# A change to a kernel

A Trainium2 kernel in raw Bass. Each change is traced through the code before it is run; then its result is given, and at the end why.

## The inputs

From the reference program:

~~~python
D_MODEL = 2048
BATCH = 1
SEQ = 256
DEPTH = 2
MIX_WIDTH = D_MODEL
RWKV_WIDTH = MIX_WIDTH // 2
RWKV_HEAD = 64
RWKV_HEADS = RWKV_WIDTH // RWKV_HEAD
DECAY_LORA = 64
ICLR_LORA = 64
VRES_LORA = 32
GATE_LORA = 128
ATTN_WIDTH = MIX_WIDTH - RWKV_WIDTH
ATTN_HEAD = 128
ATTN_HEADS = ATTN_WIDTH // ATTN_HEAD
MOBA_BLOCK = 256
MOBA_TOPK = 3
QUERY_CHUNK = 16
ROPE_THETA = 10000.0
D_FF = 4 * D_MODEL
NORM_EPS = 1e-6
LNX_EPS = 64e-5
N_SHIFT = 3 * RWKV_WIDTH + DECAY_LORA + ICLR_LORA + GATE_LORA
N_IN = N_SHIFT + 3 * ATTN_WIDTH
kernel_name = 'hybrid_rwkv7_moba_sandwich'
_drawn_inputs = setup_inputs
def setup_inputs(seed: int = 0) -> dict:
    key = jax.random.key(seed)
    ks = iter(jax.random.split(key, 32))
    nrm = lambda shape, scale: jax.random.normal(next(ks), shape, jnp.float32) * scale
    gain = lambda shape: 1.0 + nrm(shape, 0.05)
    unif = lambda shape: jax.random.uniform(next(ks), shape, jnp.float32)
    L, Lv, C = DEPTH, DEPTH - 1, RWKV_WIDTH
    return {
        'x': nrm((BATCH, SEQ, D_MODEL), 1.0),
        'norm_mix_pre': gain((L, D_MODEL)),
        'norm_mix_post': gain((L, D_MODEL)),
        'norm_mlp_pre': gain((L, D_MODEL)),
        'norm_mlp_post': gain((L, D_MODEL)),
        'w_in': nrm((L, D_MODEL, N_IN), D_MODEL ** -0.5),
        'w_in_vres': nrm((Lv, D_MODEL, VRES_LORA), D_MODEL ** -0.5),
        'shift_mu': unif((L, N_SHIFT)),
        'shift_mu_vres': unif((Lv, VRES_LORA)),
        'decay_w0': nrm((L, C), 0.5),
        'decay_w2': nrm((L, DECAY_LORA, C), 0.5 * DECAY_LORA ** -0.5),
        'iclr_a0': nrm((L, C), 0.5),
        'iclr_a2': nrm((L, ICLR_LORA, C), 0.5 * ICLR_LORA ** -0.5),
        'vres_v0': nrm((Lv, C), 0.5),
        'vres_v2': nrm((Lv, VRES_LORA, C), 0.5 * VRES_LORA ** -0.5),
        'gate_g2': nrm((L, GATE_LORA, C), GATE_LORA ** -0.5),
        'k_k': 0.85 + nrm((L, C), 0.05),
        'k_a': gain((L, C)),
        'r_k': nrm((L, RWKV_HEADS, RWKV_HEAD), 0.1),
        'lnx_gain': gain((L, C)),
        'lnx_bias': nrm((L, C), 0.01),
        'w_out': nrm((L, MIX_WIDTH, D_MODEL), MIX_WIDTH ** -0.5),
        'w_up': nrm((L, D_MODEL, D_FF), D_MODEL ** -0.5),
        'w_down': nrm((L, D_FF, D_MODEL), D_FF ** -0.5),
    }
def setup_inputs(seed=0):
    import zlib
    import numpy as np
    out = dict(_drawn_inputs(seed))
    spreads = {}
    factors = {'k_k': 4.206, 'lnx_bias': 5.364}
    for name, (base, spread) in spreads.items():
        noise = np.random.default_rng([zlib.crc32(name.encode()), seed]).standard_normal(out[name].shape)
        drawn = base * np.exp(spread * noise) if base else spread * noise
        out[name] = __import__('jax').numpy.asarray(drawn.astype(out[name].dtype))
    for name, factor in factors.items():
        out[name] = (out[name] * factor).astype(out[name].dtype)
    return out
~~~

## The kernel

This version passes the check below. Parts that the changes do not touch are left out, as marked.

~~~python
from contextlib import ExitStack
import numpy as np
import concourse.bass as bass
from concourse import mybir
F32 = mybir.dt.float32
F32R = mybir.dt.float32r
I8 = mybir.dt.uint8
ALU = mybir.AluOpType
ACT = mybir.ActivationFunctionType
AX = mybir.AxisListType
P = 128
SEQ = 256
D = 2048
DEPTH = 2
# ... lines 15 to 21 left out
CHUNK = 64
NCH = SEQ // CHUNK
VRES = 32
DECAY_C = 0.5 * float(np.exp(-0.5))
SHIFT = DECAY_C * CHUNK
EPS = 1e-6
LNX_EPS = 64e-5
SCALE = P ** -0.5
LEVELS = 6
ROUND = 4
SK = 4
LEAD = 3
# ... lines 34 to 40 stand in the diff
    c = np.zeros((P, NCONST), np.float32)
    row, col = np.arange(P)[:, None], np.arange(P)[None, :]
    c[:, C_ID:C_ID + P] = row == col
    c[:, C_BLK:C_BLK + P] = row // HEAD == col // HEAD
    c[:, C_ONE:C_ONE + P] = 1
    same = row // CHUNK == col // CHUNK
    strict, incl = same & (row < col), same & (row <= col)
    c[:, C_GRAM:C_GRAM + 512] = np.concatenate([strict, incl, strict, incl], 1)
    tri = np.where(row <= col, 0, -1e30).T
    c[:, C_CAUS:C_CAUS + 384] = np.concatenate([tri, np.zeros((P, P)), tri], 1)
# ... lines 51 to 59 left out
    levels = np.zeros((P, LEVELS, 2, P // 2), np.float32)
    for l in range(LEVELS):
        b = 1 << l
        low = (row // (2 * b) == col // (2 * b)) & (row // b % 2 == 1) & (col // b % 2 == 0)
# ... lines 64 to 66 left out
def trunk(nc, consts, levels, x, norm_mix_pre, norm_mix_post, norm_mlp_pre, norm_mlp_post, w_in, w_in_vres,
          shift_mu, shift_mu_vres, decay_w0, decay_w2, iclr_a0, iclr_a2, vres_v0, vres_v2,
          gate_g2, k_k, k_a, r_k, lnx_gain, lnx_bias, w_out, w_up, w_down, out):
    with ExitStack() as ctx:
# ... lines 71 to 75 left out
        mb = [ctx.enter_context(nc.psum_tensor(f"mix_bank{i}", [P, 512], F32)) for i in range(4)]
# ... lines 77 to 86 left out
        drv = sb("drv", [P, DEPTH, NDRV])
        cst = sb("cst", [P, NCONST])
        lvl = sb("lvl", [P, LEVELS, 2, P // 2], I8)
# ... lines 90 to 92 left out
        sh = sb("sh", [P, 3, SEQ])
        rn = sb("rn", [P, SEQ])
        t1 = sb("t1", [P, SEQ])
        ldc = sb("ldc", [P, NCH, CHUNK + 1])
# ... lines 97 to 102 left out
        AR = sb("AR", [P, 2, 2, P])
# ... lines 104 to 109 left out
        St = sb("St", [P, NCH, P])
        yn = sb("yn", [P, 2, P])
        ysq = Rb
        yf = sb("yf", [P, SEQ])
        gs = sb("gs", [P, SEQ])
        small = sb("small", [P, 16])
        qr = sb("qr", [P, 2, SEQ])
        xs = sb("xs", [P, 2, SEQ])
        sm = sb("sm", [P, 384])
        vt = AKV
        Stmp = yf[:, 0:P]
# ... lines 121 to 123 left out
        X = yof[:, 3072:3584].rearrange("p (n t) -> p n t", n=4)
        pt = yof[:, 3584:3968]
        ident = cst[:, C_ID:C_ID + P]
        blk = cst[:, C_BLK:C_BLK + P]
        ones = cst[:, C_ONE:C_ONE + P]
        col_shift, col_nshift = cst[:, C_COL:C_COL + 1], cst[:, C_COL + 1:C_COL + 2]
        col_eps, col_lnx = cst[:, C_COL + 2:C_COL + 3], cst[:, C_COL + 3:C_COL + 4]
        dsh = yof[:, 3072:3072 + 3 * SEQ].rearrange("p (a b) -> p a b", b=SEQ)
        hp = cst[:, C_SCAN:C_SCAN + NCH * (CHUNK + 1)]
# ... lines 133 to 143 left out
        clears = sem("clears")
        prm_turned, prm_ready, drv_ready = sem("prm_turned"), sem("prm_ready"), sem("drv_ready")
# ... lines 146 to 149 left out
        h_f, h_hi, h_ready = sem("h_f"), sem("h_hi"), sem("h_ready")
        out_turned, out_copied, stored = sem("out_turned"), sem("out_copied"), sem("stored")
        l_diff, l_shift, l_tanh, l_ready = sem("l_diff"), sem("l_shift"), sem("l_tanh"), sem("l_ready")
        names = ["lw_in", "pair_done", "diffed", "shifted", "v_kept", "kk_sq", "lora_w", "lora_a", "lora_g", "lora_v",
                 "w_tanh", "a_tanh", "g_out", "v_tanh", "ld_ready", "cum_ready", "e_pos", "e_neg", "e_chunk",
                 "kf_ready", "k2_ready", "af_ready", "v_gate", "v_diff", "v_gated", "v_ready",
                 "t1_ready", "n2_sum", "n2_root", "n2_max", "n2_inv", "kk_ready", "b_ready", "scaled",
# ... lines 157 to 163 stand in the diff
        start = {}
        k = t = 0
        for l in range(DEPTH):
            for name, slots, tiles in (("lora", 4, 2), ("vres", l and 1, l and 1), ("pairs", 96, 48),
                                       ("out", 32, 16), ("mlp", 256, 128)):
                start[l, name] = (k, t)
                k, t = k + slots, t + tiles
# ... lines 171 to 178 left out
        def blocks(ap, lv, odd):
            dims = "p a" if len(ap.shape) == 3 else "p"
            ap = ap.rearrange(f"{dims} (n h b) -> {dims} n h b", h=2, b=1 << lv)
            return ap[:, :, :, odd, :] if dims == "p a" else ap[:, :, odd, :]
        def packed(ap, lv):
            dims = "p a" if len(ap.shape) == 3 else "p"
            return ap.rearrange(f"{dims} (n b) -> {dims} n b", b=1 << lv)
# ... lines 186 to 193 left out
        def _(sp):
# ... lines 195 to 212 left out
            sp.dma_start(cst[:, :], consts).then_inc(const_in, 16)
            for place, a, b in ((qr, 0, 4), (xs, 4, LEVELS)):
# ... lines 215 to 271 left out
            sp.wait_ge(out_copied, 8)
            for u in range(2):
                sp.dma_start(out[0, P * u:P * u + P, :],
                             yo[:, 8 * u:8 * u + 8, :].rearrange("p a b -> p (a b)")).then_inc(stored, 16)
            sp.wait_ge(stored, 32)
        @block.gpsimd
        def _(pool):
# ... lines 279 to 285 stand in the diff
                rows = [(MU, shift_mu[l], 26), (W0, decay_w0[l], 8), (A0, iclr_a0[l], 8), (KK, k_k[l], 8),
                        (KA, k_a[l], 8), (RK, r_k[l].rearrange("h d -> (h d)"), 8), (LG, lnx_gain[l], 8),
                        (LB, lnx_bias[l], 8)]
                if l:
                    rows.append((V0, vres_v0[l - 1], 8))
                for at, src, n in rows:
# ... lines 292 to 301 left out
                pool.dma_start(lw[0:64, 0, :], decay_w2[l][:, cols]).then_inc(e["lw_in"], 16)
                pool.dma_start(lw[64:128, 0, :], iclr_a2[l][:, cols]).then_inc(e["lw_in"], 16)
                pool.dma_start(lw[:, 1, :], gate_g2[l][:, cols]).then_inc(e["lw_in"], 16)
                if l:
                    pool.dma_start(lw[0:VRES, 2, :], vres_v2[l - 1][:, cols]).then_inc(e["lw_in"], 16)
            pair_weights(0, 0)
# ... lines 308 to 315 stand in the diff
                pool.wait_ge(e["pair_done"], n + 1)
                pool.wait_ge(tile_out, tiles)
                nc.gpsimd.tensor_tensor(dsh[:, 2, :], zt[:, 2, 0:SEQ], zt[:, 2, 1:SEQ + 1],
                                        ALU.subtract).then_inc(e["diffed"], 1)
                pool.wait_ge(e["lora_g"], n + 1)
                if l:
# ... lines 322 to 326 left out
                if l == 0:
                    pool.wait_ge(e["shifted"], 3 * n + 3)
                    nc.gpsimd.tensor_copy(vf[:, bass.ds(i, 1), :], sh[:, 2:3, :]).then_inc(e["v_kept"], 1)
            for l in range(DEPTH):
# ... lines 331 to 336 left out
                nc.gpsimd.memset(yof, 0.0).then_inc(clears, 1)
        @block.tensor
        def _(pe):
            mm, turned = nc.tensor.matmul, nc.tensor.transpose
            def tick(k, d, j, act, kt, b0, first, last):
# ... lines 342 to 346 left out
                for b in range(2):
                    cols = slice(256 * j + P * b, 256 * j + P * b + P)
                    if not last:
                        mm(bank[b0 + b][:, :], whi[r][:, cols], pair, start=first, stop=False)
                    m = mm(bank[b0 + b][:, 0:SEQ], wlo[r][:, cols], act[:, kt, 0, :], start=False, stop=False)
                    if last:
                        m = mm(bank[b0 + b][:, :], whi[r][:, cols], pair, start=False, stop=True)
# ... lines 354 to 377 left out
            def pre_norm(m, squares):
                for j in range(KT):
                    pe.wait_ge(squares, KT * m + j + 1)
                    mm(mb[0][:, 0:SEQ], ones, sh[:, j % 3, :], start=j == 0,
# ... lines 382 to 399 left out
            def mixer(l, i, n, tiles, fill):
                V = n + 1
                pe.wait_ge(e["pair_done"], V)
                pe.wait_ge(e["kk_sq"], V)
                mm(mb[3][:, 0:SEQ], blk, rn[:, :], start=True, stop=True).then_inc(e["n2_sum"], 1)
# ... lines 405 to 408 left out
                mm(mb[0][:, 0:SEQ], lw[0:64, 0, :], lact[0:64, 0, :], start=True, stop=True).then_inc(e["lora_w"], 1)
                mm(mb[1][:, 0:SEQ], lw[64:P, 0, :], lact[64:P, 0, :], start=True, stop=True).then_inc(e["lora_a"], 1)
                mm(mb[2][:, 0:SEQ], lw[:, 1, :], lact[:, 1, :], start=True, stop=True).then_inc(e["lora_g"], 1)
                fill(3)
                pe.wait_ge(e["n2_root"], V)
                if l:
                    mm(mb[3][:, 0:SEQ], lw[0:VRES, 2, :], lact[0:VRES, 2, :], start=True,
                       stop=True).then_inc(e["lora_v"], 1)
                fill(5)
# ... lines 418 to 420 left out
                mm(mb[3][:, SEQ:2 * SEQ], blk, t1[:, :], start=True, stop=True).then_inc(e["bonus_sum"], 1)
                fill(3)
# ... lines 423 to 427 left out
                for u in range(2):
                    for a, src in enumerate((btl[:, u, :], ktl[:, u, :], sh[:, 2, P * u:P * u + P])):
                        m = turned(mb[u][:, P * a:P * a + P], src, ident)
                    m.then_inc(e["turned"], 1)
                fill(2)
                for unit in range(4):
                    h, u = unit // 2, unit % 2
                    b = mb[(unit + 2) % 4]
                    if unit == 0:
                        pe.wait_ge(e["g_out"], V)
                    if unit == 1:
                        pe.wait_ge(e["bonus_ready"], V)
# ... lines 440 to 442 left out
                    ar = AR[hs, u, :, :].rearrange("p a b -> p (a b)")
                    mm(b[:, 0:256], ktl[hs, u, :], ar, start=True, stop=True)
                    mm(b[:, 256:512], btl[hs, u, :], ar, start=True, stop=True).then_inc(e["gram_sum"], 1)
                    fill(1 if unit < 3 else 2)
# ... lines 447 to 450 left out
                fill(1)
                for unit in range(4):
                    h, u = unit // 2, unit % 2
                    at = P * u + HEAD * h
                    m = mm(mb[3][:, at:at + HEAD], G[:, unit, 0, :], tm[:, u, 2, HEAD * h:HEAD * h + HEAD],
                           start=True, stop=True)
                m.then_inc(e["akv_sum"], 1)
                for lv in range(1, LEVELS):
                    for w in range(2):
                        pe.wait_ge(e["level_done"], 2 * LEVELS * n + (2 if lv == 1 else 2 * lv - 1 + w))
                        if lv == 1 and w == 0:
                            pe.wait_ge(e["akv_out"], V)
                        for unit in (2 * w, 2 * w + 1):
                            at = HEAD * (unit % 2)
                            m = mm(packed(mb[2 + w][:, at:at + HEAD], lv), G[:, unit, 2, :],
                                   blocks(TT[:, unit, 0, :], lv, 0), start=True, stop=True)
                        m.then_inc(e["x_sum"], 1)
                    fill(1)
                    for w in range(2):
                        pe.wait_ge(e["x_out"], 2 * (LEVELS - 1) * n + 2 * lv - 1 + w)
                        for unit in (2 * w, 2 * w + 1):
                            at = HEAD * (unit % 2)
                            if lv < LEVELS - 1:
                                mm(packed(mb[w][:, at:at + HEAD], lv), TT[:, unit, 1, :],
                                   blocks(X[:, unit, :], lv, 0), start=True, stop=True)
                            m = mm(packed(mb[w][:, P + at:P + at + HEAD], lv), X[:, unit, :],
                                   blocks(TT[:, unit, 1, :], lv, 1), start=True, stop=True)
                        m.then_inc(e["t_sum"], 1)
                    fill(1)
                wait_alone(pe, e["level_done"], 2 * LEVELS * (n + 1))
                for c in range(NCH):
                    u, rows = c // 2, slice(CHUNK * (c % 2), CHUNK * (c % 2) + CHUNK)
                    if c:
                        pe.wait_ge(e["s_out"], (NCH - 1) * n + c)
                        mm(mb[0][rows, 0:P], AR[:, u, 0, rows], St[:, c, :], start=True,
                           stop=True).then_inc(e["r_sum"], 1)
                        fill(1)
                        wait_alone(pe, e["r_out"], (NCH - 1) * n + c)
                    rhs = Rb if c else AKV
                    for h in range(2):
                        hs = slice(HEAD * h, HEAD * h + HEAD)
# ... lines 492 to 499 stand in the diff
                    if c < NCH - 1:
                        mm(mb[2][:, 0:P], tm[rows, u, 0, :], U[rows, u, :], start=True, stop=False)
                        mm(mb[2][:, 0:P], tm[rows, u, 1, :], tm[rows, u, 2, :], start=False,
                           stop=True).then_inc(e["s_sum"], 1)
                    if c % 2:
                        for h in range(2):
                            hs = slice(HEAD * h, HEAD * h + HEAD)
                            at = P * u + HEAD * h
                            mm(mb[3][:, at:at + HEAD], G[:, 2 * h + u, 1, :], tm[:, u, 2, hs], start=False,
                               stop=False, skip_group_check=True)
                            m = mm(mb[3][:, at:at + HEAD], G[:, 2 * h + u, 3, :], U[:, u, hs], start=False,
                                   stop=True, skip_group_check=True)
                        m.then_inc(e["y_sum"], 1)
                    if c == 0:
                        pe.wait_ge(e["roped"], V)
                        mm(mb[1][:, 0:P], qr[:, 0, 0:P], qr[:, 1, 0:P], start=True, stop=True)
                        mm(mb[1][:, P:3 * P], qr[:, 0, P:2 * P], qr[:, 1, :], start=True,
                           stop=True).then_inc(e["score_sum"], 1)
                    elif c < NCH - 1:
                        fill(1)
                pe.wait_ge(e["masked"], V)
                for u in range(2):
                    m = turned(mb[1][:, P * u:P * u + P], zt[:, 5, 1 + P * u:1 + P * u + P], ident)
                m.then_inc(e["va_turned"], 1)
                pe.wait_ge(e["probs"], V)
                for j in range(3):
                    m = turned(mb[2][:, P * j:P * j + P], sm[:, P * j:P * j + P], ident)
                m.then_inc(e["p_turned"], 1)
                fill(2)
                pe.wait_ge(e["va_out"], V)
# ... lines 530 to 536 stand in the diff
                m.then_inc(e["y_turned"], 1)
                fill(100)
            for l in range(DEPTH):
                if l == 0:
                    pe.wait_ge(x_ready, 8)
                    pre_norm(0, sq_x)
                k, t = start[l, "lora"]
                group(k, 0, t, hT, 2 * (1 - l), KT * 2 * l)
                if l:
# ... lines 546 to 550 left out
                    for kt in range(KT):
                        cols = slice(VRES * kt, VRES * kt + P)
                        pair = hT[:, kt, :, :].rearrange("p a b -> p (a b)")
                        if kt == 0:
                            mm(bank[2][:, :], whi[r][:, cols], pair, start=True, stop=False)
                        m = mm(bank[2][:, 0:SEQ], wlo[r][:, cols], hT[:, kt, 0, :], start=False, stop=False)
                        if kt:
                            m = mm(bank[2][:, :], whi[r][:, cols], pair, start=False, stop=kt == KT - 1)
# ... lines 559 to 562 left out
                def filler(ticks, end):
                    at = [0]
                    def fill(m):
                        ticks(at[0], min(end, at[0] + m))
                        at[0] = min(end, at[0] + m)
                    return fill
# ... lines 569 to 611 left out
        def _(act):
# ... lines 613 to 631 left out
            def squares(m, src, sem_in, n_in, sem_out, used):
                for j in range(KT):
# ... lines 634 to 636 left out
                    f(sh[:, j % 3, :], src[:, j, :], ACT.Square).then_inc(sem_out, 1)
            def x_norm(m):
                act.wait_ge(used_x, KT * (m + 1))
                f(t1[:, :], mb[0][:, 0:SEQ], ACT.Sqrt, bias=col_eps, scale=1.0 / D).then_inc(root_x, 1)
# ... lines 641 to 643 left out
            def y_norm(m, tiles):
                act.wait_ge(tile_out, tiles)
                for j in range(KT):
                    if KT * m + j >= 3:
                        act.wait_ge(used_y, KT * m + j - 2)
                    if j < 3:
                        act.wait_ge(used_x, KT * (m + 1))
                    f(sh[:, j % 3, :], yo[:, j, :], ACT.Square).then_inc(sq_y, 1)
                act.wait_ge(used_y, KT * (m + 1))
                f(rn[:, :], mb[0][:, 0:SEQ], ACT.Sqrt, bias=col_eps, scale=1.0 / D).then_inc(root_y, 1)
            def mixer(l, i, n, tiles, step, finish):
# ... lines 655 to 662 stand in the diff
                act.wait_ge(e["lora_w"], V)
                f(eN[:, :, :].rearrange("p a b -> p (a b)"), mb[0][:, 0:SEQ], ACT.Tanh, bias=half(HALF),
                  scale=0.5).then_inc(e["w_tanh"], 1)
                act.wait_ge(e["lora_a"], V)
                f(ta[:, :], mb[1][:, 0:SEQ], ACT.Tanh, bias=half(HALF + 8), scale=0.5).then_inc(e["a_tanh"], 1)
                if l:
                    act.wait_ge(e["lora_v"], V - PAIRS)
                    f(kf[:, :], mb[3][:, 0:SEQ], ACT.Tanh, bias=half(HALF + 16), scale=0.5).then_inc(e["v_tanh"], 1)
                act.wait_ge(e["cum_ready"], V)
                f(eP[:, :, :], cs[:, :, :], ACT.Exp, bias=col_shift).then_inc(e["e_pos"], 1)
                f(eN[:, :, :], cs[:, :, 1:], ACT.Exp, bias=col_nshift, scale=-1.0).then_inc(e["e_neg"], 1)
                f(eC[:, :], cs[:, :, CHUNK], ACT.Exp).then_inc(e["e_chunk"], 1)
                step(0)
                act.wait_ge(e["lora_g"], V)
                f(gs[:, :], mb[2][:, 0:SEQ], ACT.Copy).then_inc(e["g_out"], 1)
                step(1)
# ... lines 679 to 682 left out
                step(2)
                step(3)
                act.wait_ge(e["akv_sum"], V)
                f(AKV[:, :, :].rearrange("p a b -> p (a b)"), mb[3][:, 0:256], ACT.Copy).then_inc(e["akv_out"], 1)
                for lv in range(1, LEVELS):
                    for w in range(2):
                        act.wait_ge(e["x_sum"], 2 * (LEVELS - 1) * n + 2 * lv - 1 + w)
                        f(blocks(X[:, 2 * w:2 * w + 2, :], lv, 0),
                          packed(mb[2 + w][:, 0:P].rearrange("p (a b) -> p a b", a=2), lv),
                          ACT.Copy).then_inc(e["x_out"], 1)
                    if lv == 1:
                        finish(0)
                        step(4)
                    if lv == 2:
# ... lines 697 to 699 left out
                    if lv == 3:
                        step(5)
                    if lv == 4:
                        step(6)
                for c in range(NCH):
                    u, rows = c // 2, slice(CHUNK * (c % 2), CHUNK * (c % 2) + CHUNK)
                    act.wait_ge(e["u_sum"], NCH * n + c + 1)
                    f(U[rows, u, :], mb[0][rows, P:2 * P], ACT.Copy).then_inc(e["u_out"], 1)
# ... lines 708 to 719 stand in the diff
                f(pt, mb[2][:, 0:384], ACT.Copy).then_inc(e["p_out"], 1)
                act.wait_ge(e["y_cen"], V)
                f(ysq[:, :, :], yn[:, :, :], ACT.Square).then_inc(e["y_sq"], 1)
                act.wait_ge(e["y_var"], V)
                f(small[:, 4:8], small[:, 4:8], ACT.Sqrt, bias=col_lnx, scale=1.0 / HEAD).then_inc(e["y_root"], 1)
                step(9)
# ... lines 726 to 734 stand in the diff
            for j in range(KT):
                act.wait_ge(x_ready, j // 2 + 1)
                if j >= 3:
                    act.wait_ge(used_x, j - 2)
                f(sh[:, j % 3, :], xT[:, j, :], ACT.Square).then_inc(sq_x, 1)
            for l in range(DEPTH):
                x_norm(2 * l)
# ... lines 742 to 750 left out
                f(lact[:, 1, :], lact[:, 1, :], ACT.Tanh, scale=0.5).then_inc(l_tanh, 1)
# ... lines 752 to 755 left out
                def turn(i):
                    def finish(g):
                        halves(k + 11 + 4 * g, i * 3, t + 4 + 2 * g + i * 6, (2, 2, 0)[g + 1])
                    mixer(l, i, PAIRS * l + i, t + 4 + i * 6, lambda j: hi(k + 8 + j + LEAD, i * 3), finish)
                loop(act, PAIRS - 1, turn)
                def finish(g):
                    if g < 1:
                        halves(k + 95 + 4 * g, 0, t + 46 + 2 * g, 2)
                mixer(l, PAIRS - 1, PAIRS * l + PAIRS - 1, t + 46,
                      lambda j: hi(k + 92 + j + LEAD) if j < 10 else None, finish)
# ... lines 766 to 773 left out
                y_norm(2 * l, t + KT)
# ... lines 775 to 777 left out
                for q0, nq, last in runs(l):
                    def quarter(q):
                        qq = q + q0
                        def up_turn(i):
                            for g in range(2):
                                T = t + 2 * g + qq * 32 + i * 4
                                group(k + 4 * g, qq * 16 + i * 2, T, 2 * g)
                                for b in range(2):
                                    act.wait_ge(up_relu, 64 * l + 2 * g + b + 1 + qq * 16 + i * 4)
                                    f(mT[:, bass.ds(i * 4 + 2 * g + b, 1), 0, :],
                                      AR[:, b, :, :].rearrange("p a b -> p (a b)").unsqueeze(1),
# ... lines 789 to 797 left out
                y_norm(2 * l + 1, t + 8 * KT)
# ... lines 799 to 801 left out
        def _(dve):
            tt, ts, stt = nc.vector.tensor_tensor, nc.vector.tensor_scalar, nc.vector.scalar_tensor_tensor
            flat = lambda ap: ap.rearrange("p a b -> p (a b)")
            def lo(k, d=0):
# ... lines 806 to 809 left out
                tt(wlo[r][:, :], flat(raw[r][:, :, :]), whi[r][:, :].bitcast(F32), ALU.subtract).then_inc(lo_done, 1)
            def sums(tiles, b0, dest, n=2):
                for b in range(n):
                    dve.wait_ge(half_out, tiles + b + 1)
                    tt(dest(b), bank[b0 + b][:, 0:SEQ], xl[:, b, :], ALU.add).then_inc(tile_out, 1)
# ... lines 815 to 817 left out
            def x_norm(m, l, gain):
                dve.wait_ge(root_x, m + 1)
                nc.vector.reciprocal(t1[:, :], t1[:, :]).then_inc(inv_x, 1)
                dve.wait_ge(inv_x, m + 1)
                def rest(j):
                    dve.wait_ge(h_hi, KT * m + j + 1)
                    tt(hT[:, j, 1, :], yo[:, j, :], hT[:, j, 0, :].bitcast(F32), ALU.subtract).then_inc(h_ready, 1)
                for j in range(KT):
                    stt(yo[:, j, :], xT[:, j, :], gain(j), t1[:, :], ALU.mult, ALU.mult).then_inc(h_f, 1)
# ... lines 827 to 830 left out
            def y_norm(m, gain):
                dve.wait_ge(root_y, m + 1)
                nc.vector.reciprocal(rn[:, :], rn[:, :]).then_inc(inv_y, 1)
                dve.wait_ge(inv_y, m + 1)
                def add(j):
                    dve.wait_ge(scaled_y, KT * m + j + 1)
                    tt(xT[:, j, :], xT[:, j, :], yo[:, j, :], ALU.add).then_inc(step_y, 1)
                for j in range(KT):
                    stt(yo[:, j, :], yo[:, j, :], gain(j), rn[:, :], ALU.mult, ALU.mult).then_inc(scaled_y, 1)
                    if j:
                        add(j - 1)
                add(KT - 1)
                dve.wait_ge(step_y, KT * (m + 1))
            def gain(l, which):
                return lambda j: prm[:, 2, 64 * l + 16 * which + j:64 * l + 16 * which + j + 1]
            def mixer(l, i, n, tiles, step, finish):
                V = n + 1
                col = lambda c: prm[:, l, bass.ds(c + i, 1)]
                der = lambda c: drv[:, l, bass.ds(c + i, 1)]
                for m, j in enumerate((1, 0)):
# ... lines 851 to 856 stand in the diff
                dve.wait_ge(e["ld_ready"], V)
                nc.vector.tensor_tensor_scan(flat(cs[:, :, :]), hp, flat(ldc[:, :, :]), 0.0, ALU.mult,
                                             ALU.add).then_inc(e["cum_ready"], 1)
                dve.wait_ge(tile_out, tiles)
                dve.wait_ge(e["diffed"], 3 * n + 3)
                stt(sh[:, 2, :], dsh[:, 2, :], col(MU + PAIRS * 2), zt[:, 2, 1:], ALU.mult,
                    ALU.add).then_inc(e["shifted"], 1)
                if l:
                    dve.wait_ge(e["v_tanh"], V - PAIRS)
                    ts(kf[:, :], kf[:, :], 0.5, 0.5, ALU.mult, ALU.add).then_inc(e["v_gate"], 1)
                    dve.wait_ge(e["shifted"], 3 * n + 3)
                    tt(yf[:, :].unsqueeze(1), vf[:, bass.ds(i, 1), :], sh[:, 2:3, :],
# ... lines 869 to 871 left out
                    tt(yf[:, :], yf[:, :], kf[:, :], ALU.mult).then_inc(e["v_gated"], 1)
                    dve.wait_ge(e["v_gated"], V - PAIRS)
                    tt(sh[:, 2, :], sh[:, 2, :], yf[:, :], ALU.add).then_inc(e["v_ready"], 1)
                dve.wait_ge(e["a_tanh"], V)
                ts(kf[:, :], ta[:, :], der(HKA), der(OMKA), ALU.mult, ALU.add).then_inc(e["kf_ready"], 1)
                ts(ta[:, :], ta[:, :], -0.5, -0.5, ALU.mult, ALU.add).then_inc(e["af_ready"], 1)
                dve.wait_ge(e["kf_ready"], V)
                tt(kf[:, :], sh[:, 1, :], kf[:, :], ALU.mult).then_inc(e["k2_ready"], 1)
                dve.wait_ge(e["k2_ready"], V)
                stt(t1[:, :], sh[:, 0, :], col(RK), kf[:, :], ALU.mult, ALU.mult).then_inc(e["t1_ready"], 1)
                step(0)
                dve.wait_ge(e["n2_root"], V)
                ts(rn[:, :], rn[:, :], 1e-12, None, ALU.max).then_inc(e["n2_max"], 1)
                dve.wait_ge(e["n2_max"], V)
                nc.vector.reciprocal(rn[:, :], rn[:, :]).then_inc(e["n2_inv"], 1)
                dve.wait_ge(e["n2_inv"], V)
                stt(rn[:, :], sh[:, 1, :], der(NKK), rn[:, :], ALU.mult, ALU.mult).then_inc(e["kk_ready"], 1)
                dve.wait_ge(e["kk_ready"], V)
                dve.wait_ge(e["af_ready"], V)
                tt(ta[:, :], rn[:, :], ta[:, :], ALU.mult).then_inc(e["b_ready"], 1)
                ch = lambda ap: ap.rearrange("p (u c t) -> p u c t", u=2, t=CHUNK)
                half = lambda j: AR[:, :, j, :].rearrange("p u (c t) -> p u c t", t=CHUNK)
                by_u = lambda ap: ap.rearrange("p (u c) t -> p u c t", u=2)
                dve.wait_ge(e["e_pos"], V)
                for u in range(2):
# ... lines 897 to 899 left out
                    tt(cc(AR[:, u, 0, :]), cc(rn[:, toks]), eP[:, c4, 0:CHUNK], ALU.mult)
                    tt(cc(AR[:, u, 1, :]), cc(sh[:, 0, toks]), eP[:, c4, 1:], ALU.mult).then_inc(e["scaled"], 1)
                dve.wait_ge(e["e_neg"], V)
                tt(flat(ktl[:, :, :]), kf[:, :], flat(eN[:, :, :]), ALU.mult).then_inc(e["scaled"], 1)
                dve.wait_ge(e["b_ready"], V)
                tt(flat(btl[:, :, :]), ta[:, :], flat(eN[:, :, :]), ALU.mult).then_inc(e["scaled"], 1)
                step(1)
# ... lines 907 to 909 left out
                tt(t1[:, :], mb[3][:, SEQ:2 * SEQ], sh[:, 2, :], ALU.mult).then_inc(e["bonus_ready"], 1)
                step(2)
                for unit in range(4):
                    dve.wait_ge(e["gram_sum"], 4 * n + unit + 1)
                    tt(G[:, unit, :, :].rearrange("p a b -> p (a b)"), mb[(unit + 2) % 4][:, :],
                       cst[:, C_GRAM:C_GRAM + 512], ALU.mult).then_inc(e["gram_ready"], 1)
                step(3)
# ... lines 917 to 919 left out
                mask = lambda lv, j: packed(lvl[:, lv, j, :].unsqueeze(1).to_broadcast([P, 2, HEAD]), lv)
                for w in range(2):
# ... lines 922 to 924 left out
                    nc.vector.copy_predicated(blocks(TT[:, us, 1, :], 0, 1), mask(0, 1),
                                              blocks(G[:, us, 2, :], 0, 1)).then_inc(e["level_done"], 1)
                for lv in range(1, LEVELS):
                    for w in range(2):
                        us = slice(2 * w, 2 * w + 2)
                        wait_alone(dve, e["t_sum"], 2 * (LEVELS - 1) * n + 2 * lv - 1 + w)
                        new = lambda j: packed(mb[w][:, P * j:P * j + P].rearrange("p (a b) -> p a b", a=2), lv)
                        if lv < LEVELS - 1:
                            nc.vector.copy_predicated(blocks(TT[:, us, 0, :], lv, 0), mask(lv, 0), new(0))
                        nc.vector.copy_predicated(blocks(TT[:, us, 1, :], lv, 1), mask(lv, 1),
                                                  new(1)).then_inc(e["level_done"], 1)
                    if lv == 1:
                        finish(0)
                        step(4)
                    if lv == 2:
                        dve.wait_ge(tile_out, tiles + 2)
# ... lines 941 to 946 stand in the diff
                           cst[:, C_SIN:C_SIN + SEQ].unsqueeze(1).to_broadcast([P, 2, SEQ]),
                           ALU.mult).then_inc(e["roped_s"], 1)
                        step(5)
                    if lv == 4:
                        step(6)
                        dve.wait_ge(e["roped_c"], V)
                        dve.wait_ge(e["roped_s"], V)
                        tt(qr[:, :, :], qr[:, :, :], xs[:, :, :], ALU.add).then_inc(e["roped"], 1)
                dve.wait_ge(e["akv_out"], V)
                dve.wait_ge(e["e_chunk"], V)
                for c in range(NCH):
                    u, rows = c // 2, slice(CHUNK * (c % 2), CHUNK * (c % 2) + CHUNK)
# ... lines 959 to 964 stand in the diff
                            ALU.mult).then_inc(e["s_tmp"], 1)
                        dve.wait_ge(e["s_tmp"], (NCH - 1) * n + c + 1)
                        stt(St[:, c + 1, :], St[:, c, :], eC[:, c:c + 1], Stmp, ALU.mult,
# ... lines 968 to 986 stand in the diff
                ts(sm[:, 0:P], sm[:, 0:P], small[:, 14:15], None, ALU.mult)
                ts(sm[:, P:3 * P], sm[:, P:3 * P], small[:, 15:16], None, ALU.mult).then_inc(e["probs"], 1)
                ys = mb[3][:, 0:256].rearrange("p (a b) -> p a b", b=HEAD)
                y4 = flat(yn[:, :, :]).rearrange("p (a b) -> p a b", b=HEAD)
                wide = lambda ap: ap.unsqueeze(2).to_broadcast([P, 4, HEAD])
                dve.wait_ge(e["y_sum"], 2 * n + 2)
                nc.vector.tensor_reduce(small[:, 0:4], ys, AX.X, ALU.add).then_inc(e["y_mean"], 1)
                dve.wait_ge(e["y_mean"], 2 * n + 1)
                ts(small[:, 0:4], small[:, 0:4], 1.0 / HEAD, None, ALU.mult).then_inc(e["y_mean"], 1)
                dve.wait_ge(e["y_mean"], 2 * n + 2)
                tt(y4, ys, wide(small[:, 0:4]), ALU.subtract).then_inc(e["y_cen"], 1)
                dve.wait_ge(e["y_sq"], V)
                nc.vector.tensor_reduce(small[:, 4:8], flat(ysq[:, :, :]).rearrange("p (a b) -> p a b", b=HEAD),
                                        AX.X, ALU.add).then_inc(e["y_var"], 1)
                dve.wait_ge(e["y_root"], V)
                nc.vector.reciprocal(small[:, 4:8], small[:, 4:8]).then_inc(e["y_rinv"], 1)
                dve.wait_ge(e["y_rinv"], V)
                tt(y4, y4, wide(small[:, 4:8]), ALU.mult).then_inc(e["y_norm"], 1)
                step(9)
                dve.wait_ge(e["o_hi"], V)
                tt(mT[:, bass.ds(PAIRS + i, 1), 1, :], mb[1][:, 0:256].unsqueeze(1),
# ... lines 1008 to 1026 stand in the diff
                                      flat(place[:, :, :])[:, 0:P * (b - a)]).then_inc(lvl_ready, 1)
            dve.wait_ge(lvl_ready, 2)
            dve.wait_ge(prm_turned, 1)
            nc.vector.tensor_copy(flat(prm[:, :, :]), mb[3][:, 0:384]).then_inc(prm_ready, 1)
            dve.wait_ge(prm_ready, 1)
            for l in range(DEPTH):
                pl = lambda c, n=8: prm[:, l, c:c + n]
# ... lines 1034 to 1045 stand in the diff
                x_norm(2 * l, l, gain(l, 0))
                k, t = start[l, "lora"]
                splits(k, 0)
                sums(t, 2 * (1 - l), lambda b: zt[:, 3 + b, 1:])
                if l:
                    k, t = start[l, "vres"]
                    lo(k + LEAD)
# ... lines 1053 to 1055 left out
                for j in range(2 + l):
                    rows = slice(0, P if j < 2 else VRES)
                    tt(lact[rows, j, :], zt[rows, 3 + j, 0:SEQ], zt[rows, 3 + j, 1:], ALU.subtract).then_inc(l_diff, 1)
                    dve.wait_ge(l_diff, 2 * l + j + 1)
                    mu = prm[rows, l, MU + 24 + j:MU + 25 + j]
                    stt(lact[rows, j, :], lact[rows, j, :], mu, zt[rows, 3 + j, 1:], ALU.mult,
                        ALU.add).then_inc(l_shift, 1)
                dve.wait_ge(l_tanh, 2 * l + 2)
                ts(lact[:, 1, :], lact[:, 1, :], 0.5, 0.5, ALU.mult, ALU.add).then_inc(l_ready, 1)
# ... lines 1065 to 1070 left out
                def turn(i):
                    def finish(g):
                        sums(t + 4 + 2 * g + i * 6, (2, 2, 0)[g + 1], place((1, 2, 0)[g + 1]))
                    mixer(l, i, PAIRS * l + i, t + 4 + i * 6, lambda j: lo(k + 8 + j + LEAD, i * 3), finish)
                loop(dve, PAIRS - 1, turn)
                def finish(g):
                    if g < 1:
                        sums(t + 46 + 2 * g, 2, place(g + 2))
                mixer(l, PAIRS - 1, PAIRS * l + PAIRS - 1, t + 46,
                      lambda j: lo(k + 92 + j + LEAD) if j < 10 else None, finish)
# ... lines 1081 to 1090 left out
                y_norm(2 * l, gain(l, 1))
                x_norm(2 * l + 1, l, gain(l, 2))
                k, t = start[l, "mlp"]
                for q0, nq, last in runs(l):
                    def quarter(q):
                        qq = q + q0
                        def up_turn(i):
                            for g in range(2):
# ... lines 1099 to 1101 left out
                                hid = lambda b: AR[:, b, :, :].rearrange("p a b -> p (a b)")
                                for b in range(2):
                                    dve.wait_ge(half_out, T + b + 1)
                                    tt(hid(b), bank[2 * g + b][:, 0:SEQ], xl[:, b, :], ALU.add).then_inc(up_sum, 1)
                                for b in range(2):
                                    dve.wait_ge(up_sum, M + b + 1)
                                    stt(hid(b), hid(b), 0.0, hid(b), ALU.max, ALU.mult).then_inc(up_relu, 1)
                                for b in range(2):
                                    dve.wait_ge(up_hi, M + b + 1)
                                    at = bass.ds(i * 4 + 2 * g + b, 1)
                                    tt(mT[:, at, 1, :], hid(b).unsqueeze(1), mT[:, at, 0, :].bitcast(F32),
                                       ALU.subtract).then_inc(tile_out, 1)
                        loop(dve, 4, up_turn)
                        def down_turn(i):
                            for g in range(2):
                                splits(k + 32 + 4 * g, qq * 16 + i * 2)
                                T = t + 16 + 2 * g + qq * 32 + i * 4
                                M = 64 * l + 2 * g + qq * 16 + i * 4
                                for b in range(2):
                                    dve.wait_ge(half_out, T + b + 1)
                                    tt(xl[:, b, :], bank[2 * g + b][:, 0:SEQ], xl[:, b, :],
                                       ALU.add).then_inc(down_sum, 1)
                                for b in range(2):
                                    dve.wait_ge(down_sum, M + b + 1)
# ... lines 1126 to 1132 stand in the diff
                    loop(dve, nq, quarter)
                y_norm(2 * l + 1, gain(l, 3))
            for b8 in range(8):
                dve.wait_ge(out_turned, b8 + 1)
                u, tile = b8 // 4, 4 * (b8 % 4)
                at = (16 * u + tile) * P
                nc.vector.tensor_copy(yof[:, at:at + 512], (bank + mb)[b8][:, :]).then_inc(out_copied, 1)
# ... lines 1140 to 1156 left out
~~~

## The check

Each version is built for the chip and then run in the instruction-level simulator with its race detector on. The run must end, and the outputs must be finite and agree with the reference within bounds. A version can fail by a data race, a semaphore race, a deadlock, NaN or inf, wrong values, a read of memory that it has not written, or a refusal by the build. The simulator fills memory that was never written with NaN and refuses most reads of bytes that still belong to an earlier tile. The race detector takes semaphore waits and drains, with what follows from them, as order. Queue order serves between TensorE's matmuls and transposes, except in the row-tile case below; on another engine it does not order a compute instruction's write after an earlier compute instruction's read, whatever the distance. It also counts as data races, when nothing orders them, two engines on one PSUM bank and 32-partition quadrant, reads included; two matmuls from different row tiles of one tiling mode into one bank and quadrant; and two Pool instructions in which different Q7 cores both read or both write the same 16 partitions, the cores being counted from each operand's start partition. A wait on an engine's compute instruction covers its earlier compute instructions. Most reads of SBUF or PSUM bytes last written under another tensor's name are refused, padding included.

## Change 1, to the kernel above

~~~diff
--- before.py
+++ after.py
@@ -34,7 +34,7 @@
 OUT_TILES = ((0, 1, 2, 3), (8, 9, 10, 11), (4, 5, 12, 13), (6, 7, 14, 15))
 OUT_ORDER = ((0, 0), (0, 1), (0, 2), (1, 0), (1, 1), (1, 2), (0, 3), (1, 3))
 MU, MU_V, W0, A0, V0, KK, KA, RK, LG, LB, NPRM = 0, 26, 27, 35, 43, 51, 59, 67, 75, 83, 91
-HALF, HKA, OMKA, NKK, NDRV = 0, 24, 32, 40, 48
+HALF, HKA, OMKA, NKK, KK2, NDRV = 0, 24, 32, 40, 48, 56
 C_ID, C_BLK, C_ONE, C_GRAM, C_CAUS, C_COS, C_SIN, C_SCAN, C_COL = 0, 128, 256, 384, 896, 1280, 1536, 1792, 2052
 NCONST = C_COL + 4
 def shape_constants():
@@ -157,7 +157,7 @@
                  "bonus_sum", "bonus_ready", "turned", "tm_ready", "gram_sum", "gram_ready", "tt_reset",
                  "n_turned", "level_done", "x_sum", "x_out", "t_sum", "akv_sum", "akv_out", "r_sum", "r_out",
                  "u_sum", "u_out", "s_sum", "s_tmp", "s_out", "y_sum", "y_mean", "y_cen", "y_sq", "y_var", "y_root",
-                 "y_rinv", "y_norm", "y_turned", "y_gain", "y_bonus", "y_gated", "y_hi",
+                 "y_rinv", "y_norm", "y_turned", "y_gain", "y_bonus", "y_scaled", "y_gated", "y_hi", "x_free",
                  "swapped", "roped_c", "roped_s", "roped", "va_turned", "va_out", "score_sum", "masked", "smax",
                  "nmax", "expd", "rsum", "probs", "p_turned", "p_out", "o_sum", "o_hi"]
         e = {n: sem("m_" + n) for n in names}
@@ -279,7 +279,7 @@
             stage = tm[:, :, :, :].rearrange("p a b c -> p (a b) c")
             nc.gpsimd.memset(stage[:, 0:3, :], 0.0).then_inc(stage_clear, 1)
             nc.gpsimd.memset(zt[:, :, 0:1], 0.0).then_inc(clears, 1)
-            nc.gpsimd.memset(ldc[:, :, 0:1], 0.0).then_inc(clears, 1)
+            nc.gpsimd.memset(ldc[:, :, 0:1], 0.0).then_inc(e["x_free"], 1)
             nc.gpsimd.memset(St[:, 0, :], 0.0).then_inc(e["pair_done"], 1)
             pool.wait_ge(stage_clear, 1)
             for l in range(DEPTH):
@@ -308,8 +308,7 @@
             pool.wait_ge(const_in, 48)
             def unit(l, i, n, tiles, after):
                 pool.wait_ge(tile_out, tiles - 2)
-                pool.wait_ge(e["level_done"], 2 * LEVELS * n)
-                pool.wait_ge(clears, 1)
+                pool.wait_ge(e["x_free"], n + 1)
                 for j in (1, 0):
                     nc.gpsimd.tensor_tensor(dsh[:, j, :], zt[:, j, 0:SEQ], zt[:, j, 1:SEQ + 1],
                                             ALU.subtract).then_inc(e["diffed"], 1)
@@ -492,8 +491,10 @@
                         m = mm(mb[0][rows, P + HEAD * h:P + HEAD * h + HEAD], TT[rows, 2 * h + u, 1, rows],
                                rhs[rows, u, hs], start=True, stop=True)
                     m.then_inc(e["u_sum"], 1)
-                    mm(mb[3][rows, P * u:P * u + P], AR[:, u, 1, rows], St[:, c, :], start=True, stop=False,
-                       skip_group_check=True)
+                    m = mm(mb[3][rows, P * u:P * u + P], AR[:, u, 1, rows], St[:, c, :], start=True, stop=False,
+                           skip_group_check=True)
+                    if c == 0:
+                        m.then_inc(e["x_free"], 1)
                     if c < NCH - 1:
                         fill(1)
                     pe.wait_ge(e["u_out"], NCH * n + c + 1)
@@ -530,7 +531,7 @@
                 pe.wait_ge(e["p_out"], V)
                 mm(mb[1][:, 0:2 * P], vt[:, 0, :], pt[:, 0:2 * P], start=True, stop=False)
                 mm(mb[1][:, P:2 * P], vt[:, 1, :], pt[:, 2 * P:3 * P], start=False, stop=True).then_inc(e["o_sum"], 1)
-                fill(4)
+                fill(3)
                 pe.wait_ge(e["y_norm"], V)
                 for u in range(2):
                     m = turned(mb[0][:, P * u:P * u + P], yn[:, u, :], ident)
@@ -655,8 +656,6 @@
                 V = n + 1
                 col = lambda c: prm[:, l, bass.ds(c + i, 1)]
                 half = lambda c: drv[:, l, bass.ds(c + i, 1)]
-                act.wait_ge(e["shifted"], 3 * n + 1)
-                f(rn[:, :], sh[:, 1, :], ACT.Square, scale=col(KK)).then_inc(e["kk_sq"], 1)
                 finish(-1)
                 act.wait_ge(e["n2_sum"], V)
                 f(rn[:, :], mb[3][:, 0:SEQ], ACT.Sqrt).then_inc(e["n2_root"], 1)
@@ -708,12 +707,13 @@
                     if c == 0:
                         step(7)
                     if c == 2:
+                        finish(1)
+                        step(8)
+                    if c == 3:
                         act.wait_ge(e["nmax"], V)
                         for a, (x0, x1) in enumerate(((0, P), (P, 3 * P))):
                             f(sm[:, x0:x1], sm[:, x0:x1], ACT.Exp, bias=small[:, 10 + a:11 + a], scale=SCALE,
                               accum_out=small[:, 12 + a:13 + a]).then_inc(e["expd"], 1)
-                        finish(1)
-                        step(8)
                 act.wait_ge(e["va_turned"], V)
                 f(vt[:, :, :].rearrange("p a b -> p (a b)"), mb[1][:, 0:256], ACT.Copy).then_inc(e["va_out"], 1)
                 act.wait_ge(e["p_turned"], V)
@@ -726,9 +726,9 @@
                 act.wait_ge(e["o_sum"], V)
                 f(mT[:, bass.ds(PAIRS + i, 1), 0, :], mb[1][:, 0:256].unsqueeze(1), ACT.Copy).then_inc(e["o_hi"], 1)
                 step(10)
+                step(11)
                 act.wait_ge(e["y_gated"], V)
                 f(mT[:, bass.ds(i, 1), 0, :], yf[:, :].unsqueeze(1), ACT.Copy).then_inc(e["y_hi"], 1)
-                step(11)
             act.wait_ge(const_in, 48)
             for j in range(LEAD):
                 hi(j)
@@ -851,6 +851,9 @@
                     dve.wait_ge(e["diffed"], 3 * n + m + 1)
                     stt(sh[:, j, :], dsh[:, j, :], col(MU + PAIRS * j), zt[:, j, 1:], ALU.mult,
                         ALU.add).then_inc(e["shifted"], 1)
+                    if j:
+                        dve.wait_ge(e["shifted"], 3 * n + 1)
+                        stt(rn[:, :], sh[:, 1, :], der(KK2), sh[:, 1, :], ALU.mult, ALU.mult).then_inc(e["kk_sq"], 1)
                 finish(-1)
                 dve.wait_ge(e["w_tanh"], V)
                 ts(ldc[:, :, 1:], eN[:, :, :], -DECAY_C, -DECAY_C, ALU.mult, ALU.add).then_inc(e["ld_ready"], 1)
@@ -941,6 +944,12 @@
                         tt(qr[:, :, :], zt[:, 3:5, 1:],
                            cst[:, C_COS:C_COS + SEQ].unsqueeze(1).to_broadcast([P, 2, SEQ]),
                            ALU.mult).then_inc(e["roped_c"], 1)
+                    if lv == 2:
+                        dve.wait_ge(e["g_out"], V)
+                        dve.wait_ge(e["bonus_ready"], V)
+                        stt(t1[:, :], t1[:, :], col(LB), gs[:, :], ALU.add, ALU.mult).then_inc(e["y_bonus"], 1)
+                        dve.wait_ge(e["y_bonus"], V)
+                        ts(gs[:, :], gs[:, :], col(LG), None, ALU.mult).then_inc(e["y_gain"], 1)
                     if lv == 3:
                         dve.wait_ge(e["swapped"], 2 * n + 2)
                         tt(xs[:, :, :], xs[:, :, :],
@@ -959,6 +968,18 @@
                     if c:
                         dve.wait_ge(e["r_sum"], (NCH - 1) * n + c)
                         tt(Rb[rows, u, :], mb[0][rows, 0:P], AKV[rows, u, :], ALU.add).then_inc(e["r_out"], 1)
+                    if c == 1:
+                        step(7)
+                        dve.wait_ge(e["score_sum"], V)
+                        tt(sm[:, :], mb[1][:, 0:384], cst[:, C_CAUS:C_CAUS + 384], ALU.add).then_inc(e["masked"], 1)
+                        dve.wait_ge(e["masked"], V)
+                        nc.vector.tensor_reduce(small[:, 8:9], sm[:, 0:P], AX.X, ALU.max)
+                        nc.vector.tensor_reduce(small[:, 9:10], sm[:, P:3 * P], AX.X, ALU.max).then_inc(e["smax"], 1)
+                    if c == 2:
+                        dve.wait_ge(e["smax"], V)
+                        ts(small[:, 10:12], small[:, 8:10], -SCALE, None, ALU.mult).then_inc(e["nmax"], 1)
+                        finish(1)
+                        step(8)
                     if c < NCH - 1:
                         dve.wait_ge(e["s_sum"], (NCH - 1) * n + c + 1)
                         stt(Stmp, mb[2][:, 0:P], eC[:, c:c + 1], blk, ALU.mult,
@@ -968,19 +989,6 @@
                             ALU.add).then_inc(e["s_out"], 1)
                         if c < NCH - 2:
                             dve.wait_ge(e["s_out"], (NCH - 1) * n + c + 1)
-                    if c == 0:
-                        step(7)
-                        dve.wait_ge(e["score_sum"], V)
-                        tt(sm[:, :], mb[1][:, 0:384], cst[:, C_CAUS:C_CAUS + 384], ALU.add).then_inc(e["masked"], 1)
-                    if c == 1:
-                        dve.wait_ge(e["masked"], V)
-                        nc.vector.tensor_reduce(small[:, 8:9], sm[:, 0:P], AX.X, ALU.max)
-                        nc.vector.tensor_reduce(small[:, 9:10], sm[:, P:3 * P], AX.X, ALU.max).then_inc(e["smax"], 1)
-                        dve.wait_ge(e["smax"], V)
-                        ts(small[:, 10:12], small[:, 8:10], -SCALE, None, ALU.mult).then_inc(e["nmax"], 1)
-                    if c == 2:
-                        finish(1)
-                        step(8)
                 dve.wait_ge(e["expd"], 2 * n + 2)
                 nc.vector.reciprocal(small[:, 14:16], small[:, 12:14]).then_inc(e["rsum"], 1)
                 dve.wait_ge(e["rsum"], V)
@@ -1008,19 +1016,16 @@
                    mT[:, bass.ds(PAIRS + i, 1), 0, :].bitcast(F32), ALU.subtract)
                 step(10)
                 dve.wait_ge(e["y_turned"], V)
-                ts(yf[:, :], mb[0][:, 0:SEQ], col(LG), col(LB), ALU.mult, ALU.add).then_inc(e["y_gain"], 1)
                 dve.wait_ge(e["y_gain"], V)
-                dve.wait_ge(e["bonus_ready"], V)
-                tt(yf[:, :], yf[:, :], t1[:, :], ALU.add).then_inc(e["y_bonus"], 1)
-                dve.wait_ge(e["y_bonus"], V)
-                dve.wait_ge(e["g_out"], V)
-                tt(yf[:, :], yf[:, :], gs[:, :], ALU.mult).then_inc(e["y_gated"], 1)
+                tt(yf[:, :], mb[0][:, 0:SEQ], gs[:, :], ALU.mult).then_inc(e["y_scaled"], 1)
+                dve.wait_ge(e["y_scaled"], V)
+                tt(yf[:, :], yf[:, :], t1[:, :], ALU.add).then_inc(e["y_gated"], 1)
+                step(11)
                 if l == 0:
                     dve.wait_ge(e["v_kept"], V)
                 dve.wait_ge(e["y_hi"], V)
                 tt(mT[:, bass.ds(i, 1), 1, :], yf[:, :].unsqueeze(1), mT[:, bass.ds(i, 1), 0, :].bitcast(F32),
                    ALU.subtract).then_inc(e["pair_done"], 1)
-                step(11)
             dve.wait_ge(const_in, 48)
             for place, a, b in ((qr, 0, 4), (xs, 4, LEVELS)):
                 nc.vector.tensor_copy(lvl[:, a:b, :, :].rearrange("p a b c -> p (a b c)"),
@@ -1034,12 +1039,14 @@
                 ts(drv[:, l, HALF:HALF + 24], pl(W0, 24), 0.5, None, ALU.mult)
                 ts(drv[:, l, HKA:HKA + 8], pl(KA), 0.5, None, ALU.mult)
                 ts(drv[:, l, OMKA:OMKA + 8], pl(KA), -0.5, 1.0, ALU.mult, ALU.add)
-                ts(drv[:, l, NKK:NKK + 8], pl(KK), -1.0, None, ALU.mult).then_inc(drv_ready, 1)
+                ts(drv[:, l, NKK:NKK + 8], pl(KK), -1.0, None, ALU.mult)
+                tt(drv[:, l, KK2:KK2 + 8], pl(KK), pl(KK), ALU.mult).then_inc(drv_ready, 1)
             for b8 in range(8):
                 dve.wait_ge(x_turned, b8 + 1)
                 nc.vector.tensor_copy(flat(xT[:, 2 * b8:2 * b8 + 2, :]), (bank + mb)[b8][:, :]).then_inc(x_ready, 1)
             dve.wait_ge(x_ready, 8)
-            dve.wait_ge(clears, 2)
+            dve.wait_ge(clears, 1)
+            dve.wait_ge(e["x_free"], 1)
             for j in range(LEAD):
                 lo(j)
             for l in range(DEPTH):
@@ -1126,7 +1133,7 @@
                                     at = bass.ds(i * 4 + 2 * g + b, 1)
                                     tt(yo[:, at, :], yo[:, at, :], xl[:, b, :].unsqueeze(1),
                                        ALU.add).then_inc(tile_out, 1)
-                        dve.wait_ge(clears, 3 + l)
+                        dve.wait_ge(clears, 2 + l)
                         loop(dve, 3 if last else 4, down_turn)
                         if last:
                             down_turn(3)
~~~

### Trace

1. The diff in order.
- `KK2` at drv columns 48 to 55; `NDRV` 56, so drv grows 2·8·4 = 64 bytes a partition.
- Semaphores `y_scaled`, `x_free` added.
- The ldc memset increments `x_free`, not `clears`.
- Pool `unit` waits `x_free` n+1; waits on `level_done` and `clears` go.
- PE increments `x_free` on the c == 0 matmul into mb[3].
- `fill(4)` becomes `fill(3)`.
- ACT loses the Square into rn and its `shifted` wait.
- ACT at c == 2 does `finish(1)`, `step(8)`; Exp moves to c == 3.
- ACT `step(11)` goes before the `y_gated` wait.
- DVE writes rn (`kk_sq`).
- DVE at lv == 2 folds t1 and gs.
- DVE: `step(7)`, mask and maxima move to c == 1, `nmax`, `finish(1)` and `step(8)` to the front of c == 2.
- DVE tail: product with gs, sum with t1, `step(11)` earlier.
- drv gets KK squared; `clears` waits drop by one.

2. `x_free` counts. The Pool memset makes 1, and PE adds one per mixer. Unit 0 waits 1, unit 1 waits 2, unit 15 waits 16, that is, PE's increment from mixer 14. Can PE's increment meet a wait meant for the memset? DVE waits `x_free` 1 before any `lo`, and PE's mixer 0 needs `kk_sq`, which needs `diffed`, which needs Pool past its own wait. Only the memset can meet 1, and each later increment needs the preceding unit. No ambiguity.

3. Does the wait free X? `dsh` begins at yof 3072: planes 0 and 1 take 3072 to 3583, exactly X; plane 2 begins at 3584, where `pt` begins. X is read by PE in the lv loop, then `wait_alone(pe, e["level_done"], 2 * LEVELS * (n + 1))` precedes c == 0. The increment sits on a later matmul, so its completion covers those reads. ACT's X writes were awaited by PE through `x_out`. DVE's reads of dsh 0 and 1 for mixer n precede `scaled` and the level work which PE has awaited. Plane 2 keeps `pair_done` n+1, which follows the `p_out`/`o_sum` chain. The new point is later than the old one. Could that starve anything? Unit n+1 also needs `tile_out` tiles−2 of the next pair, which `finish(1)` at c == 2 supplies, after c == 0 anyway.

4. `clears`. Pool reads zt column 0 itself, so its memset must be ordered by a wait. `x_free` 1 is on the ldc memset, issued after the zt memset on Pool, and a wait on a compute instruction covers its engine's earlier compute instructions. DVE waits `clears` 1 and `x_free` 1. The yof memsets then give 2 and 3; DVE waits `2 + l`, which is 2 and 3. Consistent. Any `clears` wait in left-out lines cannot be judged.

5. The new `kk_sq`. The loop order is j = 1, 0; the inner block runs at j = 1 only, after `shifted` 3n+1 (n = 0: 1; n = 5: 16; n = 15: 46). The value sh·KK²·sh equals the former (KK·sh)². Both tensor inputs start at partition 0, in SBUF; the scalar is [P,1] fp32.

Is drv ordered for DVE's own read? drv is written on DVE before the xT copies, and `dve.wait_ge(x_ready, 8)` covers them with everything earlier. Closed.

Is rn free? In mixer n−1 its last readers are DVE's AR products before `scaled`, and DVE later waits `gram_sum`, which PE issues after `scaled`. At a layer start `step_y` covers the `scaled_y` reads of rn. PE reads rn after `kk_sq`; ACT overwrites after `n2_sum`.

6. The removed ACT wait on `shifted`. ACT's next acts are `finish(-1)` and `n2_sum`. Within a layer, ACT last waited `y_gated`, which lies after DVE's `finish(1)` reads of xl. The body of `halves` is left out; its tile argument is unchanged. The later ACT writes of eN, ta and gs wait on PE matmuls issued after `pair_done` V, which includes all of mixer n−1 on DVE, the new reads of gs included.

7. lv == 2. `g_out` and `bonus_ready` are awaited; t1 = (t1+LB)·gs, then `y_bonus` is awaited before gs is overwritten by gs·LG. PE's read of t1 ended with `bonus_sum`, which `bonus_ready` follows. Result: norm·LG·gs + (t1+LB)·gs, the old (norm·LG+LB+t1)·gs. The tail awaits `y_gain`, reads one PSUM operand, mb[0], then awaits `y_scaled`. `Stmp` lies in yf; its last reader is `s_out` 3n+3, awaited by PE at c == 3 and so before `y_turned`. Algebra and order both hold.

8. Chunk loop for a possible cycle.
- c = 0: DVE gives `s_out` 1 without waiting on scores; PE issues scores after `roped`, then waits `s_out`, gives `r_sum` 1.
- c = 1: DVE gives `r_out` 1, masks after `score_sum` (already issued), reduces; then `s_sum` 2, `s_out` 2.
- c = 2: `r_out` 2, `smax`, `nmax`, `finish(1)`, `step(8)`, then `s_out` 3.
- c = 3: `r_out` 3, then `expd`.

ACT at c = 2 needs `u_sum`, then halves and `step(8)`; at c = 3 it takes `nmax`, already issued. The tiles of `finish(1)` need PE ticks. If a group is 16 ticks, 32 are needed; printed fills give 3+5+3+2+5+1+10 = 29, c = 0 makes 30, c = 1 makes 33, before `s_out` 3 is wanted. Unprinted fills only add. No cycle appears.

9. Banks and small. PE rewrites mb[1] only after `masked` V. During the mask at c == 1 PE works on mb[0], mb[2], mb[3]. small[8:10] is awaited through `smax` before `ts`; ACT's Exp rewrites sm after `nmax`, which follows both reductions. The pair's earlier readers of small[10:12] finished at `expd`.

10. `step(11)` and `fill(3)`. Could ACT or DVE stand in a step while PE needs `y_hi`? PE's remaining ticks are in `fill(100)`, after `y_turned`, which needs `y_norm` only; neither engine's `step(11)` precedes that signal on DVE. ACT's `hi` comes before its `y_gated` wait, and DVE's `lo` after issuing `y_gated`. PE's next `pair_done` wait is after `fill(100)`, so slots are released. The ring waits themselves are left out, but nothing PE owes them depends on `y_hi`. The dropped tick is taken up by `fill(100)`.

11. Correction to step 1's weight: `drv_ready` still increments once per layer, now on a later instruction, so any wait on it covers more, not less.

12. Weighing. The riskiest new access is Pool's dsh write over X under `x_free`; the `level_done` wait before PE's c == 0 matmul closes it. Next is DVE's rn write, closed by `gram_sum` and `step_y`. No race, cycle or arithmetic change was found; the left-out ring and `halves` bodies leave some doubt. The forecast is that it passes.

Verdict before the run: it passes the check (chance of passing: 86 in 100).

### Result

The version passed the check.

## Why change 1 passed

A near version deadlocked:

~~~text
DeadlockException: Deadlock detected!
simulate(): machine quiescent with 17 timeline(s) still parked — deadlock:
  core 0 I-1416: parked on SemWait { wait: SyncWait { sync_type: semaphore, id: 108, ant_name: Some("tile_out"), wait_mode: sem_ge_reg, wait_value: None, wait_reg: Some("Pool_tmp_1412") }, receive_overhead_ns: 8 }
  core 0 I-1624: parked on SemWait { wait: SyncWait { sync_type: semaphore, id: 138, ant_name: Some("h_ready"), wait_mode: sem_ge_imm, wait_value: Some(1), wait_reg: None }, receive_overhead_ns: 12 }
[cut]
~~~

From that version to this one:

~~~diff
--- before.py
+++ after.py
@@ -1046,5 +1046,6 @@
                 nc.vector.tensor_copy(flat(xT[:, 2 * b8:2 * b8 + 2, :]), (bank + mb)[b8][:, :]).then_inc(x_ready, 1)
             dve.wait_ge(x_ready, 8)
-            dve.wait_ge(clears, 2)
+            dve.wait_ge(clears, 1)
+            dve.wait_ge(e["x_free"], 1)
             for j in range(LEAD):
                 lo(j)
@@ -1133,5 +1134,5 @@
                                     tt(yo[:, at, :], yo[:, at, :], xl[:, b, :].unsqueeze(1),
                                        ALU.add).then_inc(tile_out, 1)
-                        dve.wait_ge(clears, 3 + l)
+                        dve.wait_ge(clears, 2 + l)
                         loop(dve, 3 if last else 4, down_turn)
                         if last:
~~~

The fragile place is the bookkeeping around the moved increment. The ldc memset now ends in `.then_inc(e["x_free"], 1)`, so `clears` gets 1 from the zt memset and then one per `memset(yof, 0.0)`: 2 and 3. In the kernel before the change the two start-up memsets gave 2, which matched `clears` waits of 2 and `3 + l`. The new waits, `clears` 1 with `x_free` 1, then `2 + l`, match the new counts.

The near version kept the old waits. `dve.wait_ge(clears, 2)` stands before the first `lo(j)` and before `x_norm`. The second `clears` increment is the yof memset, which Pool's program reaches only behind its `tile_out` waits, and DVE makes the tiles. The message shows a wait for `tile_out` to reach the value in `Pool_tmp_1412` and a wait for `h_ready` 1, which DVE's `x_norm` gives. DVE's own parked wait is cut, so naming it is likely, not shown. `3 + l` would also have hung at layer 0; not run.

The rule comes from the code: a semaphore wait needs increments that can precede it. X stays safe because PE waits for `level_done` 2·LEVELS·(n+1) before the matmul that increments `x_free`.

On a chip. No chip run of this version is shown, and a pass in the simulator leaves that open.

The trace in hindsight. The forecast was right. Step 4 decided it: it recounted `clears` as 1, then 2 and 3, against waits of 1 and `2 + l`. Step 2 showed that only the memset can meet `x_free` 1, and step 3 covered X. Step 5's "PE issues after `scaled`" rests on left-out PE lines, and step 8's "If a group is 16 ticks" on an unprinted group body; its sum of 29, then 30 and 33, recounts. Step 4's doubt about unseen `clears` waits, and the doubts over the ring and `halves`, are settled for the simulator by the pass.

To carry over. When an increment moves from one semaphore to another, recount every wait on the old one, and check that the next remaining increment does not itself depend on what the engine that waits does after the wait.
